# A change to a kernel

A Trainium2 kernel in Tile for eight cores. Each change is traced through the code before it is run; then its result is given, and at the end why.

## The inputs

From the reference program:

~~~python
D_MODEL = 1024
BATCH = 1
SEQ = 256
DEPTH = 2
N_MIXERS = 2
N_CONV_LAYERS = (DEPTH + 1) // 2
N_ATTN_LAYERS = DEPTH // 2
N_HEADS = 16
HEAD_DIM = D_MODEL // N_HEADS
MOBA_BLOCK = 256
MOBA_TOP_K = 3
Q_CHUNK = 64
CONV_WIDTH = 31
D_FF = 4 * D_MODEL
N_MOD = 6
EPS = 1e-6
kernel_name = "hybrid_conv_moba_adaln_trunk"
_drawn_inputs = setup_float32
def setup_float32(seed: int = 0) -> dict:
    key = jax.random.key(0)
    ks = iter(jax.random.split(key, 32))
    nrm = lambda shape, s: jax.random.normal(next(ks), shape, jnp.float32) * s
    D = D_MODEL
    return {
        "x": nrm((BATCH, SEQ, D), 1.0),
        "c": nrm((BATCH, D), 1.0),
        "ada_w": nrm((DEPTH, D, N_MOD * D), 0.5 * D ** -0.5),
        "ada_b": nrm((DEPTH, N_MOD * D), 0.02),
        "mix_norm_g": 1.0 + nrm((DEPTH, D), 0.1),
        "mlp_norm_g": 1.0 + nrm((DEPTH, D), 0.1),
        "conv_w_in": nrm((N_CONV_LAYERS, D, 2 * D), D ** -0.5),
        "conv_b_in": nrm((N_CONV_LAYERS, 2 * D), 0.02),
        "conv_dw": nrm((N_CONV_LAYERS, CONV_WIDTH, D), CONV_WIDTH ** -0.5),
        "conv_dw_b": nrm((N_CONV_LAYERS, D), 0.02),
        "conv_ln_g": 1.0 + nrm((N_CONV_LAYERS, D), 0.1),
        "conv_ln_b": nrm((N_CONV_LAYERS, D), 0.02),
        "conv_w_out": nrm((N_CONV_LAYERS, D, D), D ** -0.5),
        "conv_b_out": nrm((N_CONV_LAYERS, D), 0.02),
        "attn_w_qkv": nrm((N_ATTN_LAYERS, D, 3 * D), D ** -0.5),
        "attn_q_norm_g": 1.0 + nrm((N_ATTN_LAYERS, HEAD_DIM), 0.1),
        "attn_k_norm_g": 1.0 + nrm((N_ATTN_LAYERS, HEAD_DIM), 0.1),
        "attn_w_o": nrm((N_ATTN_LAYERS, D, D), D ** -0.5),
        "mlp_w1": nrm((DEPTH, D, D_FF), D ** -0.5),
        "mlp_w2": nrm((DEPTH, D_FF, D), D_FF ** -0.5),
    }
def setup_float32(seed=0):
    import zlib
    import numpy as np
    out = dict(_drawn_inputs(seed))
    spreads = {}
    factors = {'conv_b_in': 8.0,
     'conv_dw_b': 7.632,
     'conv_ln_b': 8.0,
     'conv_b_out': 8.0,
     'attn_q_norm_g': 8.0,
     'attn_k_norm_g': 6.435}
    for name, (base, spread) in spreads.items():
        noise = np.random.default_rng([zlib.crc32(name.encode()), seed]).standard_normal(out[name].shape)
        drawn = base * np.exp(spread * noise) if base else spread * noise
        out[name] = __import__('jax').numpy.asarray(drawn.astype(out[name].dtype))
    for name, factor in factors.items():
        out[name] = (out[name] * factor).astype(out[name].dtype)
    return out
def setup_inputs():
    return {k: jnp.asarray(v).astype(jnp.bfloat16) for k, v in setup_float32(0).items()}
~~~

## The kernel

This version passes the check below.

~~~python
import numpy as np
import ml_dtypes
import concourse.bass as bass
from concourse import mybir
from concourse.masks import make_identity
BF = mybir.dt.bfloat16
F32 = mybir.dt.float32
ALL = ("core_a", "core_b", "hbm")
A = mybir.ActivationFunctionType
OP = mybir.AluOpType
AX = mybir.AxisListType
ET = mybir.EngineType
G8 = [list(range(8))]
EPS = 1e-6
PIECES = ((0, 4), (4, 6), (6, 8))
def input_shard_spec():
    return {
        "c": (None, ALL),
        "ada_w": (None, ALL, None),
        "conv_dw": (None, None, ALL),
        "conv_dw_b": (None, ALL),
        "mlp_w1": (None, None, ALL),
        "mlp_w2": (None, ALL, None),
    }
def _alibi_rows():
    slopes = (2.0 ** (-8.0 * np.arange(1, 17) / 16)).astype(np.float32)
    full = slopes[:, None] * np.arange(256, dtype=np.float32)[None, :]
    parts, rest = [], full.copy()
    for _ in range(3):
        h = rest.astype(ml_dtypes.bfloat16)
        parts.append(h)
        rest = rest - h.astype(np.float32)
    rows = np.stack(parts, 0)
    return np.concatenate([rows[:, :, 0:128], rows], axis=2).reshape(3, 16 * 384)
def kernel(tc, ins, outs):
    nc = tc.nc
    P = 128
    with tc.sbuf_pool(name="sb", bufs=1) as sb, tc.psum_pool(name="psp", bufs=1) as psp:
        with tc.manual_schedule(engines={ET.SP, ET.PE, ET.DVE, ET.Activation, ET.Pool}):
            dst = {}
            def remote(name, shape, dt):
                dst[name] = sb.tile(shape, dt, name=name)
            for nme, n in (("maa", 16), ("mab", 24), ("mae", 8), ("maf", 16), ("mad", 24), ("mag", 8)):
                remote(nme, [P, 8, n], F32)
            for nme in ("ut", "ot"):
                remote(nme, [P, 8, 32], BF)
            for nme in "123":
                for i in range(2):
                    remote(f"hg{nme}{i}", [P, 4, 256], BF)
                remote("std" + nme, [P, 256], BF)
            remote("lnms", [P, 256], F32)
            remote("epsms", [P, 256], BF)
            for nme in "13":
                for i, (a, b) in enumerate(PIECES):
                    remote(f"rp{nme}{i}", [P, 8, 32 * (b - a)], BF)
            for i in range(3):
                remote(f"fin{i}", [P, 8, 256], BF)
            with tc.collective(replica_groups=G8, shared_outs=[t[:] for t in dst.values()], sems=len(dst)) as cc:
                _emit(tc, nc, ins, outs, sb, psp, P, dst, cc)
def _emit(tc, nc, ins, outs, sb, psp, P, dst, cc):
    V, S, T, G = nc.vector, nc.scalar, nc.tensor, nc.gpsimd
    def tile(shape, dt, name, tag=None):
        return sb.tile(shape, dt, name=name, tag=tag or name)
    cnt = [0]
    def psum(shape, dt, tag):
        cnt[0] += 1
        return psp.tile(shape, dt, tag=tag, name=f"{tag}_{cnt[0]}")
    free = list(cc.sems)
    def exchange(pieces):
        sent = []
        for d, s_, p, kind in pieces:
            sem = free.pop()
            sent.append((sem, cc.remote_dma_broadcast_einops(d, s_, remote_sem=sem, **{kind: p}), d))
        for sem, inc, d in sent:
            cc.wait_inc(sem, inc, acquire=[d])
    def gate(loads, ev):
        for ld in loads:
            tc.add_manual_dep(ld.ins, ev.ins.name, mybir.DependencyInfo(mybir.DependencyClass.Sync, mybir.DependencyReason.DATA), reason="pace loads")
    table = S.preload_act_table_set
    SILU, LNEXP, SIGM = "silu_and_others", "natural_log_exp_and_others", "sigmoid_and_others"
    adaw = tile([P, 2, 6144], BF, "adaw")
    def load_ada(l, j0, j1):
        return nc.sync.dma_start(out=adaw[:, l, j0 * P:j1 * P], in_=ins["ada_w"][l, :, j0 * P:j1 * P])
    load_ada(0, 0, 16)
    ct = tile([P, 1], BF, "ct")
    S.dma_start(out=ct[:], in_=ins["c"][0].rearrange("(p o) -> p o", o=1))
    table(SILU)
    va = tile([96, P], BF, "va")
    nc.sync.dma_start(out=va[:], in_=ins["ada_b"][:].rearrange("l (k p) -> (l k) p", p=P))
    vd = tile([31, P], BF, "vd")
    S.dma_start(out=vd[:], in_=ins["conv_dw"][0])
    vm = tile([17, P], BF, "vm")
    S.dma_start(out=vm[0:16, :], in_=ins["mix_norm_g"][:].rearrange("l (k p) -> (l k) p", p=P))
    xt = tile([P, 2, 1024], BF, "xt")
    for t in range(2):
        nc.sync.dma_start(out=xt[:, t, :], in_=ins["x"][0, t * P:(t + 1) * P, :])
    pid = nc.sync.partition_id()
    wci = tile([P, 8, 2, P], BF, "wci")
    def load_ci(q, h):
        src = ins["conv_w_in"][0].rearrange("(k p) (h n) -> p k h n", p=P, h=2)
        return nc.sync.dma_start(out=wci[:, 4 * q:4 * q + 4, h, :], in_=src[:, 4 * q:4 * q + 4, h, bass.ds(pid * 128, 128)])
    load_ci(0, 1)
    vi = tile([2, P], BF, "vi")
    nc.sync.dma_start(out=vi[:], in_=ins["conv_b_in"][0].rearrange("(h c) -> h c", h=2)[:, bass.ds(pid * 128, 128)])
    ident = tile([P, P], BF, "ident")
    make_identity(nc, ident[:])
    G.dma_start(out=vm[16:17, :], in_=ins["conv_dw_b"][:])
    vb = tile([48, P], BF, "vb")
    ones = tile([P, 256], BF, "ones")
    V.memset(ones[:], 1.0)
    plus8 = tile([P, 96], F32, "plus8")
    V.memset(plus8[:], 0.0)
    for c0 in (8, 32, 56, 80):
        V.memset(plus8[:, c0:c0 + 8], 0.125)
    onesm = tile([P, P], BF, "onesm")
    V.memset(onesm[:], 1.0 / 1024)
    bones = tile([P, P], BF, "bones")
    V.memset(bones[:], 0.0)
    V.memset(bones[0:64, 0:64], 1.0 / 64)
    V.memset(bones[64:128, 64:128], 1.0 / 64)
    epst = tile([P, 1], F32, "epst")
    V.memset(epst[:], EPS)
    lneps = tile([P, 1], F32, "lneps")
    V.memset(lneps[:], float(np.log(EPS)))
    esel = tile([P, P], BF, "esel")
    G.memset(esel[:], 0.0)
    G.memset(esel[0:1, :], 1.0)
    G.memset(esel[32:33, :], 1.0)
    upad = tile([P, 288], BF, "upad")
    V.memset(upad[:, 0:30], 0.0)
    V.memset(upad[:, 286:288], 0.0)
    dwc = tile([P, 32], BF, "dwc")
    V.memset(dwc[:, 31:32], 0.0)
    mst = tile([P, 32], BF, "mst")
    V.tensor_tensor(out=mst[:], in0=ident[:, 0:32], in1=ident[:, 32:64], op=OP.add)
    V.tensor_tensor(out=mst[:], in0=mst[:], in1=ident[:, 64:96], op=OP.add)
    V.tensor_tensor(out=mst[:], in0=mst[:], in1=ident[:, 96:128], op=OP.add)
    ones3 = tile([3, P], BF, "ones3")
    V.memset(ones3[:], 1.0)
    identf = tile([P, P], F32, "identf")
    V.tensor_copy(out=identf[:], in_=ident[:])
    pw = psum([P, 512], F32, "pW")
    def warm(n):
        for _ in range(n):
            T.matmul(pw[:, 0:256], lhsT=ones[:, 0:128], rhs=ones[:], start=True, stop=True)
    def rsqrt(out, in_):
        S.activation(out=out, in_=in_, func=A.Ln, bias=epst[0:in_.shape[0], :])
        return S.activation(out=out, in_=out, func=A.Exp, scale=-0.5)
    warm(12)
    cond = tile([P, 1], BF, "cond")
    S.activation(out=cond[:], in_=ct[:], func=A.Silu)
    table(LNEXP)
    pva = psum([P, 1024], BF, "pA")
    T.transpose(pva[:, 0:96], va[:], ident[0:96, 0:96])
    ab8 = tile([P, 96], F32, "ab8")
    V.scalar_tensor_tensor(out=ab8[:], in0=pva[:, 0:96], scalar=0.125, in1=plus8[:], op0=OP.mult, op1=OP.add)
    pvd = psum([P, 1024], BF, "pB")
    T.transpose(pvd[:, 0:31], vd[:], ident[0:31, 0:31])
    V.tensor_copy(out=dwc[:, 0:31], in_=pvd[:, 0:31])
    vmc = tile([P, 17], F32, "vmc")
    mixg = lambda l: vmc[:, l * 8:8 + l * 8]
    dwb = vmc[:, 16:17]
    dg = tile([P, 32, 32], BF, "dg")
    mods = tile([P, 96], F32, "mods")
    mod = lambda l, j: mods[:, l * 48 + j * 8:l * 48 + j * 8 + 8]
    mparts = {}
    def gemv(name, cols, tag):
        c0, c1 = cols
        n = c1 - c0
        pm = pw[:, 256:512] if tag is None else psum([P, 512], F32, tag)
        for i, c in enumerate(range(c0, c1)):
            l, j = c // 48, c % 48
            T.matmul(pm[:, i:i + 1], lhsT=adaw[:, l, j * P:(j + 1) * P], rhs=cond[:], start=True, stop=True)
        part = tile([P, n], F32, "mp" + name)
        ev = V.tensor_tensor(out=part[:], in0=pm[:, 0:n], in1=ab8[:, c0:c1], op=OP.add)
        allp = dst["ma" + name]
        mparts[name] = (allp, c0, n)
        return (allp[:], part[:], "R p f -> S p R f", "repeat"), ev
    def mods_sum(name):
        allp, c0, n = mparts[name]
        V.tensor_reduce(out=mods[:, c0:c0 + n], in_=allp[:].rearrange("p r f -> p f r"), axis=AX.X, op=OP.add)
    piece, ev = gemv("a", (0, 16), "pC")
    exchange([piece])
    lds = [load_ci(1, 1), load_ci(0, 0), load_ci(1, 0)]
    gate(lds[:1], ev)
    load_ada(0, 16, 40)
    xo = tile([32, 1024], BF, "xo")
    nc.sync.dma_start(out=xo[:], in_=ins["x"][0, bass.ds(pid * 32, 32), :])
    kb = tile([3, 768], BF, "kb")
    alibi_d = nc.inline_tensor(_alibi_rows(), name="alibi_rows")
    nc.sync.dma_start(out=kb[:], in_=alibi_d[:, bass.ds(pid * 768, 768)])
    wout = tile([P, 8, 1024], BF, "wout", "wo")
    def load_k(dst, src, q, n):
        return nc.sync.dma_start(out=dst[:, q * n:(q + 1) * n, :], in_=src.rearrange("(k p) n -> p k n", p=P)[:, q * n:(q + 1) * n, :])
    for q in range(2):
        load_k(wout, ins["conv_w_out"][0], q, 1)
    for q in range(2, 5):
        load_k(wout, ins["conv_w_out"][0], q, 1)
    cmask = tile([P, P], BF, "cmask")
    G.memset(cmask[:], 0.0)
    G.affine_select(out=cmask[:], in_=cmask[:], compare_op=OP.is_ge, fill=-1e30, base=0,
                    pattern=[[-1, P]], channel_multiplier=1)
    ptx = [psum([P, 4, 256], BF, "pD"), psum([P, 2, 256], BF, "pE"), psum([P, 2, 256], BF, "pG")]
    xT = lambda k: ptx[0][:, k, :] if k < 4 else ptx[k // 2 - 1][:, k % 2, :]
    pdw = psum([P, 32], F32, "pB")
    for g in range(4):
        for q in range(4):
            T.matmul(pdw[32 * q:32 * q + 32, 8 * g:8 * g + 8], lhsT=ident[:, 32 * g:32 * g + 32], rhs=dwc[:, q:32:4], start=True, stop=True, tile_position=(0, 32 * q))
    pvm = psum([P, 1024], BF, "pF")
    T.transpose(pvm[:, 0:17], vm[:], ident[0:17, 0:17])
    V.tensor_copy(out=vmc[:], in_=pvm[:, 0:17])
    dws = tile([P, 32], BF, "dws")
    V.tensor_copy(out=dws[:], in_=pdw[:])
    G.tensor_tensor(out=dg[:], in0=mst[:].unsqueeze(1).to_broadcast([P, 32, 32]), in1=dws[:].unsqueeze(2).to_broadcast([P, 32, 32]), op=OP.mult)
    kp = lambda nme: ins[nme][:].rearrange("l (k p) -> (l k) p", p=P)
    G.dma_start(out=vb[0:8, :], in_=kp("conv_ln_g"))
    G.dma_start(out=vb[8:16, :], in_=kp("conv_ln_b"))
    G.dma_start(out=vb[16:24, :], in_=kp("conv_b_out"))
    G.dma_start(out=vb[24:40, :], in_=kp("mlp_norm_g"))
    for i, nme in enumerate(("attn_q_norm_g", "attn_k_norm_g")):
        G.dma_start(out=vb[40 + i:41 + i, :].rearrange("o (h d) -> o h d", h=2), in_=ins[nme][:].unsqueeze(1).to_broadcast([1, 2, 64]))
    for t in range(2):
        for k in range(8):
            T.transpose(xT(k)[:, t * P:(t + 1) * P], xt[:, t, k * P:(k + 1) * P], ident[:])
    sq = tile([P, 3, 1024], BF, "sqx")
    ssx = tile([P, 3], F32, "ssx")
    rsx = tile([P, 2], F32, "rsx")
    S.activation(out=sq[:, 0, :], in_=xt[:, 0, :], func=A.Square, accum_out=ssx[:, 0:1])
    V.scalar_tensor_tensor(out=sq[:, 1, 0:512], in0=xt[:, 1, 512:1024], scalar=1.0, in1=xt[:, 1, 512:1024], op0=OP.mult, op1=OP.mult, accum_out=ssx[:, 2:3])
    S.activation(out=sq[:, 2, 0:512], in_=xt[:, 1, 0:512], func=A.Square, accum_out=ssx[:, 1:2])
    mods_sum("a")
    amul0 = tile([P, 8], F32, "amul0")
    V.tensor_tensor(out=amul0[:], in0=mod(0, 1), in1=mixg(0), op=OP.mult)
    shb0 = tile([P, 8], BF, "shb0")
    V.tensor_copy(out=shb0[:], in_=mod(0, 0))
    h0 = tile([P, 8, 256], BF, "h0")
    def evac0(k, eng):
        pt = xT(k)
        if eng is V:
            V.tensor_scalar(out=h0[:, k, :], in0=pt, scalar1=amul0[:, k:k + 1], scalar2=None, op0=OP.mult)
        else:
            S.activation(out=h0[:, k, :], in_=pt, func=A.Copy, scale=amul0[:, k:k + 1])
    evac0(0, V)
    V.tensor_tensor(out=ssx[:, 1:2], in0=ssx[:, 1:2], in1=ssx[:, 2:3], op=OP.add)
    rl_ = tile([P, 2], F32, "rlx")
    evac0(4, S)
    evac0(5, S)
    S.activation(out=rl_[:], in_=ssx[:, 0:2], func=A.Ln, bias=epst[:], scale=1.0 / 1024)
    S.activation(out=rsx[:], in_=rl_[:], func=A.Exp, scale=-0.5)
    table(SIGM)
    for k in (1, 2, 3, 6, 7):
        evac0(k, V)
    warm(2)
    pvi = psum([P, 1024], BF, "pA")
    T.transpose(pvi[:, 0:2], vi[:], ident[0:2, 0:2])
    pg = psum([P, 512], F32, "pF")
    prs = psum([P, 512], F32, "pC")
    for n, k in enumerate((0, 1, 2, 4, 5, 3, 6, 7)):
        if n == 6:
            for t in range(2):
                T.matmul(prs[:, t * P:(t + 1) * P], lhsT=rsx[:, t:t + 1].to_broadcast([P, P]), rhs=identf[:], start=True, stop=True)
        T.matmul(pg[:, 0:256], lhsT=wci[:, k, 1, :], rhs=h0[:, k, :], start=n == 0, stop=n == 7)
    pcs = [psum([P, 2], F32, "pD"), psum([P, 2], F32, "pE")]
    for h in (1, 0):
        for k in range(8):
            T.matmul(pcs[h][:, 0:1], lhsT=wci[:, k, h, :], rhs=shb0[:, k:k + 1], start=k == 0, stop=k == 7)
        if h == 1:
            pa = psum([P, 512], F32, "pG")
            for k in range(8):
                T.matmul(pa[:, 0:256], lhsT=wci[:, k, 0, :], rhs=h0[:, k, :], start=k == 0, stop=k == 7)
    bi = tile([P, 2], F32, "bi")
    V.tensor_copy(out=bi[:], in_=pvi[:, 0:2])
    cin = tile([P, 2], F32, "cin")
    V.tensor_tensor(out=cin[:, 1:2], in0=pcs[1][:, 0:1], in1=bi[:, 1:2], op=OP.add)
    rsb0 = tile([P, 256], F32, "rsb0")
    S.copy(out=rsb0[:], in_=prs[:, 0:256])
    gs = tile([P, 256], F32, "gs")
    V.tensor_tensor(out=gs[:], in0=pg[:, 0:256], in1=rsb0[:], op=OP.mult)
    sg = tile([P, 256], F32, "sg")
    S.activation(out=sg[:], in_=gs[:], func=A.Sigmoid, bias=cin[:, 1:2])
    table(LNEXP)
    as_ = tile([P, 256], F32, "as_")
    V.tensor_tensor(out=as_[:], in0=pa[:, 0:256], in1=rsb0[:], op=OP.mult)
    V.tensor_tensor(out=cin[:, 0:1], in0=pcs[0][:, 0:1], in1=bi[:, 0:1], op=OP.add)
    V.scalar_tensor_tensor(out=upad[:, 30:286], in0=as_[:], scalar=cin[:, 0:1], in1=sg[:], op0=OP.add, op1=OP.mult)
    u2 = tile([P, 256], BF, "u2")
    ut = dst["ut"]
    warm(3)
    ur = [tile([P, 284], BF, f"ur{g}") for g in range(4)]
    for g in range(4):
        pu = psum([P, 512], F32, ("pA", "pC", "pD", "pE")[g])
        for q in range(4):
            T.matmul(pu[32 * q:32 * q + 32, 0:284], lhsT=ident[:, 32 * g:32 * g + 32], rhs=upad[:, q:q + 284], start=True, stop=True, tile_position=(0, 32 * q))
        (S.copy if g % 2 == 0 else V.tensor_copy)(out=ur[g][:], in_=pu[:, 0:284])
    for hf in range(2):
        t0 = 128 * hf
        pc = psum([P, 512], F32, ("pF", "pG")[hf])
        for i in range(8):
            for g in range(4):
                T.matmul(pc[32 * g:32 * g + 32, 0:128], lhsT=dg[:, 8 * g + i, :], rhs=ur[g][:, 4 * i + t0:4 * i + t0 + 128], start=i == 0, stop=i == 7, tile_position=(0, 32 * g))
        if hf == 0:
            V.tensor_scalar(out=u2[:, 0:128], in0=pc[:, 0:128], scalar1=dwb, scalar2=None, op0=OP.add)
        else:
            evu = S.activation(out=u2[:, 128:256], in_=pc[:, 0:128], func=A.Identity, bias=dwb)
    piece, ev = gemv("b", (16, 40), "pC")
    exchange([(ut[:], u2[:].rearrange("p (s t) -> p s t", s=8), "R p S t -> S p R t", "rearrange"), piece])
    lds = [load_k(wout, ins["conv_w_out"][0], q, 1) for q in (5, 6, 7)]
    gate(lds[:1], evu)
    w1 = [tile([P, 8, 512], BF, "w1_0", "w1")]
    w2 = [tile([P, 4, 1024], BF, "w2_0", "w2")]
    [load_k(w1[0], ins["mlp_w1"][0], q, 4) for q in range(2)]
    bc = lambda ap, n=8: ap.unsqueeze(1).to_broadcast([P, n, 32])
    cb = lambda ap, n=8: ap.unsqueeze(2).to_broadcast([P, n, 32])
    usq = tile([P, 8, 32], BF, "usq")
    V.tensor_tensor(out=usq[:], in0=ut[:], in1=ut[:], op=OP.mult)
    pmean = psum([P, 512], F32, "pD")
    for k in range(8):
        T.matmul(pmean[:, 0:32], lhsT=onesm[:], rhs=ut[:, k, :], start=k == 0, stop=k == 7)
    psq = psum([P, 512], F32, "pE")
    for k in range(8):
        T.matmul(psq[:, 0:32], lhsT=onesm[:], rhs=usq[:, k, :], start=k == 0, stop=k == 7)
    pvb = psum([P, 1024], BF, "pA")
    T.transpose(pvb[:, 0:42], vb[0:42, :], ident[0:42, 0:42])
    pxo = psum([P, 8, 32], BF, "pB")
    for k in range(8):
        T.transpose(pxo[:, k, :], xo[:, k * P:(k + 1) * P], ident[0:32, 0:32])
    warm(16)
    msq = tile([P, 32], F32, "msq")
    S.activation(out=msq[:], in_=pmean[:, 0:32], func=A.Square)
    var = tile([P, 32], F32, "var")
    V.tensor_tensor(out=var[:], in0=psq[:, 0:32], in1=msq[:], op=OP.subtract)
    V.tensor_scalar(out=var[:], in0=var[:], scalar1=0.0, scalar2=None, op0=OP.max)
    d = tile([P, 8, 32], F32, "d")
    V.tensor_tensor(out=d[:], in0=ut[:], in1=bc(pmean[:, 0:32]), op=OP.subtract)
    vbc = tile([P, 42], F32, "vbc")
    V.tensor_copy(out=vbc[:], in_=pvb[:, 0:42])
    lng, lnb, bout = vbc[:, 0:8], vbc[:, 8:16], vbc[:, 16:24]
    mlpg = lambda l: vbc[:, 24 + l * 8:32 + l * 8]
    rln = tile([P, 32], F32, "rln")
    rsqrt(rln[:], var[:])
    table(SILU)
    V.tensor_tensor(out=d[:], in0=d[:], in1=cb(lng), op=OP.mult)
    z = tile([P, 8, 32], F32, "z")
    V.tensor_tensor(out=z[:], in0=d[:], in1=bc(rln[:]), op=OP.mult)
    V.tensor_tensor(out=z[:], in0=z[:], in1=cb(lnb), op=OP.add)
    xres = tile([P, 8, 32], F32, "xres")
    V.tensor_copy(out=xres[:], in_=pxo[:])
    qkg = tile([P, 1], F32, "qkg")
    V.scalar_tensor_tensor(out=qkg[:], in0=vbc[:, 40:41], scalar=0.125, in1=vbc[:, 41:42], op0=OP.mult, op1=OP.mult)
    vv = tile([P, 8, 32], BF, "vv")
    S.activation(out=vv[:], in_=z[:], func=A.Silu)
    table(LNEXP)
    def proj(w, rhs, xb, g1, amul, nm):
        g1A = tile([P, 8], F32, "g1A" + nm)
        V.tensor_tensor(out=g1A[:], in0=g1, in1=amul, op=OP.mult)
        xbA = tile([P, 8, 32], F32, "xbA" + nm)
        V.tensor_tensor(out=xbA[:], in0=xb[:], in1=cb(amul), op=OP.mult)
        py = [psum([P, 4, 32], F32, t) for t in ("pG", "pF")]
        xr = tile([P, 8, 32], F32, "x" + nm)
        xa = tile([P, 8, 32], BF, "xa" + nm)
        tmp = tile([P, 8, 32], F32, "tm" + nm)
        for i in range(2):
            for m in range(4 * i, 4 * i + 4):
                for k in range(8):
                    T.matmul(py[i][:, m % 4, :], lhsT=w[:, k, m * P:(m + 1) * P], rhs=rhs[:, k, :], start=k == 0, stop=k == 7)
        sl = [slice(0, 4), slice(4, 8)]
        for i, s in enumerate(sl):
            V.tensor_tensor(out=tmp[:, s, :], in0=py[i][:], in1=cb(g1A[:, s], 4), op=OP.mult)
            if i == 1:
                V.tensor_tensor(out=xr[:, sl[0], :], in0=py[0][:], in1=cb(g1[:, sl[0]], 4), op=OP.mult)
            ev = V.tensor_tensor(out=xa[:, s, :], in0=tmp[:, s, :], in1=xbA[:, s, :], op=OP.add)
        V.tensor_tensor(out=xr[:, sl[1], :], in0=py[1][:], in1=cb(g1[:, sl[1]], 4), op=OP.mult)
        for i, s in enumerate(sl):
            V.tensor_tensor(out=xr[:, s, :], in0=xr[:, s, :], in1=xb[:, s, :], op=OP.add)
        return xr, xa, ev
    def send(xr, xa, nm, tag, fill, log=None):
        s2 = tile([P, 8, 32], BF, "s2" + nm)
        for i in range(2):
            S.activation(out=s2[:, 4 * i:4 * i + 4, :], in_=xr[:, 4 * i:4 * i + 4, :], func=A.Square)
        fill()
        ps = psum([P, 512], F32, tag)
        for k in range(8):
            T.matmul(ps[:, 0:32], lhsT=onesm[:], rhs=s2[:, k, :], start=k == 0, stop=k == 7)
        ln = tile([P, 32], F32, "ln" + nm)
        S.activation(out=ln[:], in_=ps[:, 0:32], func=A.Ln, bias=epst[:])
        st = tile([P, 32], BF, "st" + nm)
        ev = S.activation(out=st[:], in_=ln[:], func=A.Exp, scale=0.5)
        hg = [dst[f"hg{nm}{i}"] for i in range(2)]
        std = dst["std" + nm]
        if log is not None:
            em = tile([P, 32], F32, "em")
            S.activation(out=em[:], in_=ln[:], func=A.Exp, bias=lneps[:])
            eb = tile([P, 32], BF, "eb")
            V.tensor_copy(out=eb[:], in_=em[:])
            ev = V.tensor_tensor(out=eb[32:64, :], in0=em[32:64, :], in1=eb[32:64, :], op=OP.subtract)
        rt = lambda t: t[:].rearrange("p (r t) -> p r t", r=8)
        exchange([(hg[i][:].rearrange("p k (r t) -> p k r t", r=8), xa[:, 4 * i:4 * i + 4, :], "R p k t -> S p k R t", "repeat") for i in range(2)]
                 + [(rt(std), st[:], "R p t -> S p R t", "repeat")]
                 + ([(rt(dst["epsms"]), eb[:], "R p t -> S p R t", "repeat"), (rt(log), ln[:], "R p t -> S p R t", "repeat")] if log is not None else []))
        if log is not None:
            return hg, std, ev, None, None
        ms = tile([P, 32], F32, "ms" + nm)
        V.tensor_scalar(out=ms[:], in0=ps[:, 0:32], scalar1=EPS, scalar2=None, op0=OP.add)
        inv = tile([P, 32], F32, "inv" + nm)
        V.reciprocal(out=inv[:], in_=ms[:])
        xm = tile([P, 8, 32], F32, "xm" + nm)
        V.tensor_tensor(out=xm[:], in0=xr[:], in1=bc(ms[:]), op=OP.mult)
        xh = tile([P, 2, 8, 32], BF, "xh" + nm)
        V.tensor_copy(out=xh[:, 0], in_=xm[:])
        V.tensor_tensor(out=xh[:, 1], in0=xm[:], in1=xh[:, 0], op=OP.subtract)
        return hg, std, ev, xh, inv
    def shift(sh, nm):
        shb = tile([P, 8], BF, "shb" + nm)
        V.tensor_copy(out=shb[:], in_=sh)
        return shb
    def shift_cols(pr_, shb, w, n, k0, k1):
        for k in range(k0, k1):
            for m in range(n):
                T.matmul(pr_[:, m:m + 1], lhsT=w(k, m), rhs=shb[:, k:k + 1], start=k == 0 and m == 0, stop=k == 7 and m == n - 1)
    def diag(pr_, n, nm):
        dm = tile([P, n, P], BF, "dm" + nm)
        V.tensor_tensor(out=dm[:], in0=ident[:].unsqueeze(1).to_broadcast([P, n, P]), in1=pr_[:, 0:n].unsqueeze(2).to_broadcast([P, n, P]), op=OP.mult)
        return dm
    def mlp_up(l, hg, std, shb, psh, nm, mid):
        pms = [psum([P, 512], F32, t) for t in ("pA", "pB", "pE", "pF")]
        hid = [tile([P, 256], BF, f"hid{nm}{m}") for m in range(4)]
        rl = [tile([P, 256], BF, f"rl{nm}{m}") for m in range(4)]
        for kh in range(2):
            for m in range(4):
                for k in range(4):
                    T.matmul(pms[m][:, 0:256], lhsT=w1[l][:, kh * 4 + k, m * P:(m + 1) * P], rhs=hg[kh][:, k, :], start=kh == 0 and k == 0, stop=False)
                if kh == 1:
                    T.matmul(pms[m][:, 0:256], lhsT=dm[:, m, :], rhs=std[:], start=False, stop=True)
            if kh == 0:
                shift_cols(psh, shb, lambda k, m: w1[l][:, k, m * P:(m + 1) * P], 4, 4, 8)
                dm = diag(psh, 4, nm)
                mid()
        for m in range(4):
            if m % 2 == 0:
                S.activation(out=rl[m][:], in_=pms[m][:, 0:256], func=A.Relu)
            else:
                V.tensor_scalar(out=rl[m][:], in0=pms[m][:, 0:256], scalar1=0.0, scalar2=None, op0=OP.max)
            V.tensor_tensor(out=hid[m][:], in0=rl[m][:], in1=rl[m][:], op=OP.mult)
        return hid
    def mlp_down(l, hid, nm, xm, during, between, half):
        g2 = mod(l, 5)
        hp = [tile([P, 8, b - a, 32], BF, f"hp{nm}{i}") for i, (a, b) in enumerate(PIECES)]
        po = [psum([P, 512], F32, t) for t in ("pC", "pD", "pG", "pA", "pB", "pE", "pF")]
        po.append(psum([P, 512], F32, "pC"))
        slot = lambda m: po[m][:, 0:256]
        def evac(m):
            i = [i for i, (a, b) in enumerate(PIECES) if a <= m < b][0]
            src = slot(m).rearrange("p (s t) -> p s t", s=8)
            dst = hp[i][:, :, m - PIECES[i][0], :]
            if m % 2 == 0:
                return S.activation(out=dst, in_=src, func=A.Copy, scale=g2[:, m:m + 1])
            return V.tensor_scalar(out=dst, in0=src, scalar1=g2[:, m:m + 1], scalar2=None, op0=OP.mult)
        extra, evs = [], []
        for ms_ in ((0, 1), (2,), (3,), (4,), (5,), (6,), (7,)):
            for k in range(4):
                for m in ms_:
                    T.matmul(slot(m), lhsT=w2[l][:, k, m * P:(m + 1) * P], rhs=hid[k][:], start=k == 0, stop=k == 3)
            for m in ms_:
                evs.append(evac(m))
            if 3 in ms_:
                extra = during()
        rp = [dst[f"rp{nm}{i}"] for i in range(3)]
        exchange(extra + [(rp[i][:], hp[i][:].rearrange("p s m t -> p s (m t)"), "R p S f -> S p R f", "rearrange") for i in range(3)])
        prs_ = []
        for i, (a, b) in enumerate(PIECES):
            prs_.append(psum([P, b - a, 32], F32, ("pD", "pB", "pA")[i]))
            for h in range(2):
                T.matmul(prs_[i][:].rearrange("p m t -> p (m t)"), lhsT=ident[:], rhs=xm[:, h, a:b, :].rearrange("p m t -> p (m t)"), start=h == 0, stop=False)
        for i, (a, b) in enumerate(PIECES):
            for r in range(8):
                T.matmul(prs_[i][:].rearrange("p m t -> p (m t)"), lhsT=ident[:], rhs=rp[i][:, r, :], start=False, stop=r == 7)
            half(i, slice(a, b), prs_[i])
            between(i)
        return evs
    mods_sum("b")
    amul1 = tile([P, 8], F32, "amul1")
    V.tensor_tensor(out=amul1[:], in0=mod(0, 4), in1=mlpg(0), op=OP.mult)
    shb1 = shift(mod(0, 3), "1")
    gb = tile([P, 8], F32, "gb")
    V.tensor_tensor(out=gb[:], in0=mod(0, 2), in1=bout, op=OP.mult)
    xb = tile([P, 8, 32], F32, "xb")
    V.tensor_tensor(out=xb[:], in0=xres[:], in1=cb(gb[:]), op=OP.add)
    x1, xa1, ev = proj(wout, vv, xb, mod(0, 2), amul1[:], "1")
    lds = [load_ada(0, 40, 48), load_k(w2[0], ins["mlp_w2"][0], 0, 2)]
    gate(lds[:1], ev)
    psh1 = psum([P, 512], F32, "pC")
    def fill1():
        warm(8)
        shift_cols(psh1, shb1, lambda k, m: w1[0][:, k, m * P:(m + 1) * P], 4, 0, 4)
        warm(1)
    hg1, std1, ev, xm1, inv1 = send(x1, xa1, "1", "pD", fill1)
    wqkv = tile([P, 8, 3, P], BF, "wqkv")
    def load_qkv(h, k0=0, k1=8):
        src = ins["attn_w_qkv"][0, :, bass.ds(pid * 128 + h * 1024, 128)].rearrange("(k p) n -> p k n", p=P)
        return nc.sync.dma_start(out=wqkv[:, k0:k1, h, :], in_=src[:, k0:k1, :])
    lds = [load_k(w2[0], ins["mlp_w2"][0], 1, 2)]
    gate(lds[:1], ev)
    def mid1():
        piece, ev = gemv("e", (40, 48), None)
        lds = [load_ada(1, 0, 16), load_qkv(0), load_qkv(1)]
        gate(lds[:1], ev)
        exchange([piece])
    hid = mlp_up(0, hg1, std1, shb1, psh1, "1", mid1)
    mods_sum("e")
    amul2 = tile([P, 8], F32, "amul2")
    shb2 = tile([P, 8], BF, "shb2")
    inva = tile([P, 8, 32], F32, "inva")
    x2 = tile([P, 8, 32], F32, "x2")
    xa2 = tile([P, 8, 32], BF, "xa2")
    def during2():
        piece, ev = gemv("f", (48, 64), None)
        return [piece]
    psc = []
    evh = {}
    def between2(i):
        if i == 1:
            psc.extend(psum([P, 512], F32, t) for t in ("pF", "pG"))
            for i in range(2):
                T.matmul(psc[i][:, 0:256], lhsT=ones3[:], rhs=kb[:, i * 384 + 128:(i + 1) * 384], start=True, stop=False)
                T.matmul(psc[i][:, 128:256], lhsT=ident[:], rhs=cmask[:], start=False, stop=False)
    def half2(i, s, pr):
        n = s.stop - s.start
        if i == 0:
            mods_sum("f")
            V.tensor_tensor(out=amul2[:], in0=mod(1, 1), in1=mixg(1), op=OP.mult)
            V.tensor_tensor(out=inva[:], in0=bc(inv1[:]), in1=cb(amul2[:]), op=OP.mult)
        evh[i] = V.tensor_tensor(out=xa2[:, s, :], in0=pr[:], in1=inva[:, s, :], op=OP.mult)
        V.tensor_tensor(out=x2[:, s, :], in0=pr[:], in1=bc(inv1[:], n), op=OP.mult)
        if i == 0:
            V.tensor_copy(out=shb2[:], in_=mod(1, 0))
    mlp_down(0, hid, "1", xm1, during2, between2, half2)
    gate([load_qkv(2, 0, 4)], evh[2])
    dmqk = []
    def fill2():
        psh2 = psum([P, 512], F32, "pE")
        shift_cols(psh2, shb2, lambda k, m: wqkv[:, k, m, :], 2, 0, 8)
        dmqk.append(diag(psh2, 2, "2"))
        warm(4)
    hg2, std2, ev, _, _ = send(x2, xa2, "2", "pC", fill2, log=dst["lnms"])
    wo = tile([P, 8, 1024], BF, "wo", "wo")
    lds = [load_qkv(2, 4, 8)] + [load_ada(1, j, j + 8) for j in (16, 24, 32)] + [load_k(wo, ins["attn_w_o"][0], q, 1) for q in range(8)]
    gate(lds[:1], ev)
    w1.append(tile([P, 8, 512], BF, "w1_1", "w1"))
    w2.append(tile([P, 4, 1024], BF, "w2_1", "w2"))
    epsb = dst["epsms"]
    pqk = [psum([P, 512], F32, t) for t in ("pA", "pB", "pC")]
    pss = [psum([P, 512], F32, t) for t in ("pD", "pE")]
    sqk = [tile([P, 256], BF, f"sqk{h}") for h in range(2)]
    qk = [tile([P, 256], BF, f"qk{h}") for h in range(2)]
    rqk = [tile([P, 256], F32, f"rqk{h}") for h in range(2)]
    vch = tile([P, 256], BF, "vch")
    vt = tile([P, 256], BF, "vt")
    def up(h, kh):
        for k in range(4):
            T.matmul(pqk[h][:, 0:256], lhsT=wqkv[:, kh * 4 + k, h, :], rhs=hg2[kh][:, k, :], start=kh == 0 and k == 0, stop=False)
    def up_shift(h, dm):
        T.matmul(pqk[h][:, 0:256], lhsT=dm, rhs=std2[:], start=False, stop=True)
    up(0, 0)
    up(1, 0)
    up(0, 1)
    up_shift(0, dmqk[0][:, 0, :])
    up(1, 1)
    up_shift(1, dmqk[0][:, 1, :])
    up(2, 0)
    for h in range(2):
        T.matmul(pss[h][:, 0:256], lhsT=esel[:], rhs=epsb[:], start=True, stop=False)
    for h in range(2):
        S.activation(out=sqk[h][:], in_=pqk[h][:, 0:256], func=A.Square)
        T.matmul(pss[h][:, 0:256], lhsT=bones[:], rhs=sqk[h][:], start=False, stop=True)
    pshv = pw[:, 256:512]
    shift_cols(pshv, shb2, lambda k, m: wqkv[:, k, 2, :], 1, 0, 8)
    dmv = diag(pshv, 1, "v")
    up(2, 1)
    up_shift(2, dmv[:, 0, :])
    for h in range(2):
        S.activation(out=rqk[h][:], in_=pss[h][:, 0:256], func=A.Ln)
    for h in range(2):
        S.activation(out=rqk[h][:], in_=rqk[h][:], func=A.Exp, scale=-0.5)
    rsb2 = tile([P, 256], F32, "rsb2")
    S.activation(out=rsb2[:], in_=dst["lnms"][:], func=A.Exp, scale=-0.5)
    V.scalar_tensor_tensor(out=qk[0][:], in0=pqk[0][:, 0:256], scalar=qkg[:], in1=rqk[0][:], op0=OP.mult, op1=OP.mult)
    V.tensor_tensor(out=qk[1][:], in0=pqk[1][:, 0:256], in1=rqk[1][:], op=OP.mult)
    V.tensor_tensor(out=vch[:], in0=pqk[2][:, 0:256], in1=rsb2[:], op=OP.mult)
    pss0 = [psum([P, P], F32, t) for t in ("pA", "pB")]
    for i in range(2):
        T.matmul(pss0[i][:], lhsT=ones3[:], rhs=kb[:, i * 384:i * 384 + 128], start=True, stop=False)
        T.matmul(pss0[i][:], lhsT=ident[:], rhs=cmask[:], start=False, stop=False)
    hd = lambda i: slice(64 * i, 64 * i + 64)
    for i in range(2):
        T.matmul(psc[i][:, 0:256], lhsT=qk[0][hd(i), 128:256], rhs=qk[1][hd(i), :], start=False, stop=True)
    for i in range(2):
        T.matmul(pss0[i][:], lhsT=qk[0][hd(i), 0:128], rhs=qk[1][hd(i), 0:128], start=False, stop=True)
    pvt = psum([P, 1024], BF, "pC")
    for t in range(2):
        T.transpose(pvt[:, t * P:(t + 1) * P], vch[:, t * P:(t + 1) * P], ident[:])
    nmx = [tile([P, 1], F32, f"nmx{j}") for j in range(4)]
    sm = [tile([P, 1], F32, f"sm{j}") for j in range(4)]
    rsm = [tile([P, 1], F32, f"rsm{j}") for j in range(4)]
    work = [(0, 256), (1, 256), (0, 128), (1, 128)]
    pb = [tile([P, n], BF, f"pb{j}") for j, (_, n) in enumerate(work)]
    pbn = [tile([P, n], BF, f"pbn{j}") for j, (_, n) in enumerate(work)]
    ptt = [tile([P, n], BF, f"ptt{j}") for j, (_, n) in enumerate(work)]
    scores = [psc[0][:, 0:256], psc[1][:, 0:256], pss0[0][:], pss0[1][:]]
    pt = [psum([P, 1024], BF, t) for t in ("pD", "pE", "pF", "pG")]
    def rowmax(j):
        return V.tensor_reduce(out=nmx[j][:], in_=scores[j], axis=AX.X, op=OP.max, negate=True)
    def normalise(j):
        V.reciprocal(out=rsm[j][:], in_=sm[j][:])
        V.tensor_scalar(out=pbn[j][:], in0=pb[j][:], scalar1=rsm[j][:], scalar2=None, op0=OP.mult)
        for b0 in range(0, work[j][1], P):
            T.transpose(pt[j][:, b0:b0 + P], pbn[j][:, b0:b0 + P], ident[:])
    for j in range(4):
        evm = rowmax(j)
        S.activation(out=pb[j][:], in_=scores[j], func=A.Exp, bias=nmx[j][:], accum_out=sm[j][:])
    V.tensor_copy(out=vt[:], in_=pvt[:, 0:256])
    piece, evd = gemv("d", (64, 88), None)
    exchange([piece])
    for j in range(4):
        normalise(j)
    S.copy(out=ptt[0][:], in_=pt[0][:, 0:256])
    S.copy(out=ptt[1][:], in_=pt[1][:, 0:256])
    V.tensor_copy(out=ptt[2][:], in_=pt[2][:, 0:128])
    V.tensor_copy(out=ptt[3][:], in_=pt[3][:, 0:128])
    vs = lambda t, i: vt[:, t * 128 + 64 * i:t * 128 + 64 * i + 64]
    po = [psum([P, 512], F32, t) for t in ("pA", "pB")]
    for i in range(2):
        T.matmul(po[0][hd(i), 0:128], lhsT=vs(0, i), rhs=ptt[i][:, 0:128], start=True, stop=False)
        T.matmul(po[0][hd(i), 0:128], lhsT=vs(1, i), rhs=ptt[i][:, 128:256], start=False, stop=True)
    for i in range(2):
        T.matmul(po[1][hd(i), 0:128], lhsT=vs(0, i), rhs=ptt[2 + i][:], start=True, stop=True)
    ob = tile([P, 256], BF, "ob")
    S.copy(out=ob[:, 128:256], in_=po[0][:, 0:128])
    ev = V.tensor_copy(out=ob[:, 0:128], in_=po[1][:, 0:128])
    ot = dst["ot"]
    exchange([(ot[:], ob[:].rearrange("p (s t) -> p s t", s=8), "R p S t -> S p R t", "rearrange")])
    mods_sum("d")
    shb3 = shift(mod(1, 3), "3")
    amul3 = tile([P, 8], F32, "amul3")
    V.tensor_tensor(out=amul3[:], in0=mod(1, 4), in1=mlpg(1), op=OP.mult)
    warm(6)
    lds = [load_k(w1[1], ins["mlp_w1"][1], q, 2) for q in range(4)]
    gate(lds[:1], evm)
    gate(lds[1:], ev)
    x3, xa3, evx = proj(wo, ot, x2, mod(1, 2), amul3[:], "3")
    psh3 = psum([P, 512], F32, "pC")
    def fill3():
        warm(4)
        shift_cols(psh3, shb3, lambda k, m: w1[1][:, k, m * P:(m + 1) * P], 4, 0, 4)
        warm(3)
    hg3, std3, ev, xm3, inv3 = send(x3, xa3, "3", "pD", fill3)
    lds = [load_ada(1, 40, 48)] + [load_k(w2[1], ins["mlp_w2"][1], q, 2) for q in range(2)]
    gate(lds[:1], evx)
    gate(lds[1:2], ev)
    def mid3():
        piece, ev = gemv("g", (88, 96), None)
        exchange([piece])
    hid = mlp_up(1, hg3, std3, shb3, psh3, "3", mid3)
    mods_sum("g")
    x4 = tile([P, 8, 32], BF, "x4")
    fo = tile([P, 2, P], BF, "fo")
    PART = (slice(0, 64), slice(64, 96), slice(96, 128))
    def half4(i, s, pr):
        V.tensor_tensor(out=x4[:, s, :], in0=pr[:], in1=bc(inv3[:], s.stop - s.start), op=OP.mult)
    def rows(i):
        s = slice(*PIECES[i])
        pf = psum([P, 2, P], BF, ("pF", "pG", "pE")[i])
        for k in range(s.start, s.stop):
            g, j = k // 2, k % 2
            T.transpose(pf[32 * g:32 * g + 32, j, :], x4[:, k, :], ident[:], tile_position=(0, 32 * g))
        V.tensor_copy(out=fo[PART[i]], in_=pf[PART[i]])
    mlp_down(1, hid, "3", xm3, lambda: [], lambda i: [[], [0, 1], [2]][i] and [rows(j) for j in [[], [0, 1], [2]][i]], half4)
    fin = [dst[f"fin{i}"] for i in range(3)]
    ov = outs[0][0].rearrange("(r t) (g f) -> g t r f", t=32, g=4)
    exchange([(fin[i][PART[i]], fo[PART[i]].rearrange("p j c -> p (j c)"), "R p f -> S p R f", "repeat") for i in range(3)])
    for g in range(4):
        (nc.sync if g % 2 == 0 else nc.scalar).dma_start(out=ov[g], in_=fin[max(0, g - 1)][32 * g:32 * g + 32])
~~~

## The check

Each version is built for the chip and then run in the instruction-level simulator with its race detector on. The run must end, and the outputs must be finite and agree with the reference within bounds. A version can fail by a data race, a semaphore race, a deadlock, NaN or inf, wrong values, a read of memory that it has not written, or a refusal by the build. The simulator fills memory that was never written with NaN and refuses most reads of bytes that still belong to an earlier tile. Tile gives a tile its slot at its first write; tiles of one tag take their slots in the order in which the code first writes them, while other ready work may be reordered; a deadlock over slots is found when the kernel is built. The race detector takes semaphore waits and drains, with what follows from them, as order. Queue order serves between TensorE's matmuls and transposes, except in the row-tile case below; on another engine it does not order a compute instruction's write after an earlier compute instruction's read, whatever the distance. It also counts as data races, when nothing orders them, two engines on one PSUM bank and 32-partition quadrant, reads included; two matmuls from different row tiles of one tiling mode into one bank and quadrant; and two Pool instructions in which different Q7 cores both read or both write the same 16 partitions, the cores being counted from each operand's start partition. A wait on an engine's compute instruction covers its earlier compute instructions. Most reads of SBUF or PSUM bytes last written under another tensor's name are refused, padding included.

## Change 1, to the kernel above

~~~diff
--- before.py
+++ after.py
@@ -384,7 +384,7 @@
         ln = tile([P, 32], F32, "ln" + nm)
         S.activation(out=ln[:], in_=ps[:, 0:32], func=A.Ln, bias=epst[:])
         st = tile([P, 32], BF, "st" + nm)
-        ev = S.activation(out=st[:], in_=ln[:], func=A.Exp, scale=0.5)
+        evst = ev = S.activation(out=st[:], in_=ln[:], func=A.Exp, scale=0.5)
         hg = [dst[f"hg{nm}{i}"] for i in range(2)]
         std = dst["std" + nm]
         if log is not None:
@@ -398,7 +398,7 @@
                  + [(rt(std), st[:], "R p t -> S p R t", "repeat")]
                  + ([(rt(dst["epsms"]), eb[:], "R p t -> S p R t", "repeat"), (rt(log), ln[:], "R p t -> S p R t", "repeat")] if log is not None else []))
         if log is not None:
-            return hg, std, ev, None, None
+            return hg, std, ev, evst
         ms = tile([P, 32], F32, "ms" + nm)
         V.tensor_scalar(out=ms[:], in0=ps[:, 0:32], scalar1=EPS, scalar2=None, op0=OP.add)
         inv = tile([P, 32], F32, "inv" + nm)
@@ -429,11 +429,12 @@
             for m in range(4):
                 for k in range(4):
                     T.matmul(pms[m][:, 0:256], lhsT=w1[l][:, kh * 4 + k, m * P:(m + 1) * P], rhs=hg[kh][:, k, :], start=kh == 0 and k == 0, stop=False)
+                if kh == 0 and m == 1:
+                    shift_cols(psh, shb, lambda k, m: w1[l][:, k, m * P:(m + 1) * P], 4, 4, 8)
+                    dm = diag(psh, 4, nm)
                 if kh == 1:
                     T.matmul(pms[m][:, 0:256], lhsT=dm[:, m, :], rhs=std[:], start=False, stop=True)
             if kh == 0:
-                shift_cols(psh, shb, lambda k, m: w1[l][:, k, m * P:(m + 1) * P], 4, 4, 8)
-                dm = diag(psh, 4, nm)
                 mid()
         for m in range(4):
             if m % 2 == 0:
@@ -442,7 +443,7 @@
                 V.tensor_scalar(out=rl[m][:], in0=pms[m][:, 0:256], scalar1=0.0, scalar2=None, op0=OP.max)
             V.tensor_tensor(out=hid[m][:], in0=rl[m][:], in1=rl[m][:], op=OP.mult)
         return hid
-    def mlp_down(l, hid, nm, xm, during, between, half):
+    def mlp_down(l, hid, nm, xm, during, pre, between, half):
         g2 = mod(l, 5)
         hp = [tile([P, 8, b - a, 32], BF, f"hp{nm}{i}") for i, (a, b) in enumerate(PIECES)]
         po = [psum([P, 512], F32, t) for t in ("pC", "pD", "pG", "pA", "pB", "pE", "pF")]
@@ -460,6 +461,8 @@
             for k in range(4):
                 for m in ms_:
                     T.matmul(slot(m), lhsT=w2[l][:, k, m * P:(m + 1) * P], rhs=hid[k][:], start=k == 0, stop=k == 3)
+            if 7 in ms_:
+                pre()
             for m in ms_:
                 evs.append(evac(m))
             if 3 in ms_:
@@ -515,6 +518,10 @@
     def during2():
         piece, ev = gemv("f", (48, 64), None)
         return [piece]
+    def pre2():
+        mods_sum("f")
+        V.tensor_tensor(out=amul2[:], in0=mod(1, 1), in1=mixg(1), op=OP.mult)
+        V.tensor_copy(out=shb2[:], in_=mod(1, 0))
     psc = []
     evh = {}
     def between2(i):
@@ -526,25 +533,26 @@
     def half2(i, s, pr):
         n = s.stop - s.start
         if i == 0:
-            mods_sum("f")
-            V.tensor_tensor(out=amul2[:], in0=mod(1, 1), in1=mixg(1), op=OP.mult)
             V.tensor_tensor(out=inva[:], in0=bc(inv1[:]), in1=cb(amul2[:]), op=OP.mult)
         evh[i] = V.tensor_tensor(out=xa2[:, s, :], in0=pr[:], in1=inva[:, s, :], op=OP.mult)
         V.tensor_tensor(out=x2[:, s, :], in0=pr[:], in1=bc(inv1[:], n), op=OP.mult)
-        if i == 0:
-            V.tensor_copy(out=shb2[:], in_=mod(1, 0))
-    mlp_down(0, hid, "1", xm1, during2, between2, half2)
-    gate([load_qkv(2, 0, 4)], evh[2])
+    evs = mlp_down(0, hid, "1", xm1, during2, pre2, between2, half2)
+    for ld, ev in ((load_ada(1, 16, 20), evs[3]), (load_qkv(2, 0, 4), evs[5]), (load_qkv(2, 4, 8), evh[0]), (load_ada(1, 20, 28), evh[2])):
+        gate([ld], ev)
     dmqk = []
     def fill2():
         psh2 = psum([P, 512], F32, "pE")
         shift_cols(psh2, shb2, lambda k, m: wqkv[:, k, m, :], 2, 0, 8)
         dmqk.append(diag(psh2, 2, "2"))
         warm(4)
-    hg2, std2, ev, _, _ = send(x2, xa2, "2", "pC", fill2, log=dst["lnms"])
+    hg2, std2, ev, evst = send(x2, xa2, "2", "pC", fill2, log=dst["lnms"])
     wo = tile([P, 8, 1024], BF, "wo", "wo")
-    lds = [load_qkv(2, 4, 8)] + [load_ada(1, j, j + 8) for j in (16, 24, 32)] + [load_k(wo, ins["attn_w_o"][0], q, 1) for q in range(8)]
-    gate(lds[:1], ev)
+    lds = [load_ada(1, 28, 32), load_ada(1, 32, 40)]
+    gate(lds[:1], evst)
+    gate(lds[1:], ev)
+    lds += [load_k(wo, ins["attn_w_o"][0], q, 1) for q in range(8)]
+    for i in range(4, len(lds)):
+        gate([lds[i]], lds[i - 3])
     w1.append(tile([P, 8, 512], BF, "w1_1", "w1"))
     w2.append(tile([P, 4, 1024], BF, "w2_1", "w2"))
     epsb = dst["epsms"]
@@ -644,7 +652,6 @@
     V.tensor_tensor(out=amul3[:], in0=mod(1, 4), in1=mlpg(1), op=OP.mult)
     warm(6)
     lds = [load_k(w1[1], ins["mlp_w1"][1], q, 2) for q in range(4)]
-    gate(lds[:1], evm)
     gate(lds[1:], ev)
     x3, xa3, evx = proj(wo, ot, x2, mod(1, 2), amul3[:], "3")
     psh3 = psum([P, 512], F32, "pC")
@@ -673,7 +680,7 @@
             g, j = k // 2, k % 2
             T.transpose(pf[32 * g:32 * g + 32, j, :], x4[:, k, :], ident[:], tile_position=(0, 32 * g))
         V.tensor_copy(out=fo[PART[i]], in_=pf[PART[i]])
-    mlp_down(1, hid, "3", xm3, lambda: [], lambda i: [[], [0, 1], [2]][i] and [rows(j) for j in [[], [0, 1], [2]][i]], half4)
+    mlp_down(1, hid, "3", xm3, lambda: [], lambda: None, lambda i: [[], [0, 1], [2]][i] and [rows(j) for j in [[], [0, 1], [2]][i]], half4)
     fin = [dst[f"fin{i}"] for i in range(3)]
     ov = outs[0][0].rearrange("(r t) (g f) -> g t r f", t=32, g=4)
     exchange([(fin[i][PART[i]], fo[PART[i]].rearrange("p j c -> p (j c)"), "R p f -> S p R f", "repeat") for i in range(3)])
~~~

### Trace

1. The diff, hunk by hunk.
 - `send`: the name `evst` is added for the Exp that writes `st`. The `log` return now has four values.
 - `mlp_up`: `shift_cols` for k 4..7 and `diag` move from after the four m groups of kh 0 to after m = 1. This touches `psh` (tag pC), `dm` and `w1[l]`.
 - `mlp_down`: a new argument `pre` is called after the matmuls of m = 7 and before `evac(7)`.
 - `pre2`: takes `mods_sum("f")`, `amul2` and `shb2` out of `half2`. It touches `dst["maf"]`, `mods`, `amul2` and `shb2`.
 - Loads: `load_ada(1, 16, 20)`, `load_qkv(2, ...)` and `load_ada(1, 20, 28)` are placed after `mlp_down` with gates. The rest, with `wo`, follow `send` with chained gates.
 - `gate(lds[:1], evm)` is removed before the layer 1 `w1` loads.
 - The second `mlp_down` call passes `lambda: None`.

2. `send`. The only call with `log` unpacks `hg2, std2, ev, evst`, which is four values. The calls with "1" and "3" pass no log and reach the five-value return. `ev` still ends as the `eb` subtract in the log case. This closes on the return line.

3. `mlp_up`. Does the earlier shift break an accumulation group? `psh` lies in pC, while `pms` lies in pA, pB, pE and pF. The group in pC was opened in the fill function by `start=k == 0 and m == 0`, and k = 4..7 adds to it, with `stop` at k = 7, m = 3. The open groups of `pms[0]` and `pms[1]` are in other banks, so no `first_mm` clears their bits; the Trainium skill's PSUM page limits the clear to the bank and quadrants written.
 While the PE goes on to m = 2 in pE, DVE reads pC in `diag`: different banks, no collision. `mid()` then writes `pw[:, 256:512]`, again another bank. `dm` is written before its first use at kh = 1.
 The lambda parameters k and m are its own, so the outer m stays 1. The weights read are `w1[l][:, 4..7]`, which the same tile's loads write. This closes.

4. `pre2`, in code order. Who writes `maf` before `mods_sum("f")` reads it? The loop of `mlp_down` runs `ms_` = (0, 1), (2,), (3,), (4,), (5,), (6,), (7,).
 - First trip, (0, 1): matmuls, `evac(0)`, `evac(1)`; no call to `pre` or `during`.
 - Trip (3,): matmuls, `evac(3)`, then `extra = during()`. `during2` runs `gemv("f", (48, 64), None)`: 16 matmuls into `pw`, then DVE writes the local `mpf`. It only returns the tuple `(allp[:], part[:], ...)`. Nothing is sent here.
 - Trip (7,): matmuls, then `pre()`, hence `V.tensor_reduce(out=mods[:, 48:64], in_=maf ...)`, then `evac(7)`.
 - After the loop: `exchange(extra + [...])`. Only here does `cc.remote_dma_broadcast_einops` send the "f" piece, and only here does `cc.wait_inc(sem, inc, acquire=[d])` take `maf`.

5. Could an earlier write fill `maf`? It is created by `remote("maf", [P, 8, 16], F32)` under its own tag. "f" is gathered once, in `during2`. No memset touches it. Listing it in `shared_outs` opens it to remote writes but moves no values. So in program order its reduce precedes every wait for its only writer.

6. Could the wait still reach DVE in time through something else? `manual_schedule` lists DVE, so the reduce stays where the code puts it. Its operand has no acquire in front of it, so nothing makes it wait for the eight remote pieces. Previously `half2` ran after `exchange`, so the `wait_inc` with `acquire=[d]` stood before the reduce. The move took the read away from that wait.

7. What does the reduce see? The send could in principle be issued once `mpf` is ready, near m = 3, if its queue is free and it is not held behind the read of its own `maf`. In code order, from there to `pre` are four trips of four matmuls of 256 columns: 16 × about 110 ns, or 1.8 µs at most. The Trainium skill's DMA page gives a plain DMA a fixed cost of about 2 µs, mostly the receipt; for a broadcast to eight cores it states no smaller figure. So at least part of the bytes is likely absent at the read, and those still hold the fill for unwritten memory.
 If a peer's write lands early, the read and that write are still unordered, which is a data race on any schedule. If the read were let through, the NaN fill would also run through `mods`, `amul2` and `xa2`.

8. The other operands of `pre2`. `mixg(1)` is in `vmc`, written early. `mod(1, 1)` and `mod(1, 0)` are columns 56..63 and 48..55 of `mods`, exactly those the early reduce writes, so the fault spreads to `amul2` and `shb2`.

9. Loads. Are the ada columns complete? `gemv("d", (64, 88))` needs j = 16..39: 16..19, 20..27, 28..31 and 32..39 are loaded. wqkv part 2 gets k 0..3 and 4..7. `evs` holds m = 0..7 in order, so `evs[3]` and `evs[5]` exist. `evh[0]` and `evh[2]` are set by `half2`.
 The `wo` chain: `lds` has 2 + 8 = 10 entries, and i = 4..9 gates on i - 3 = 1..6. Each points backward, so there is no cycle. `wo` shares its tag with `wout`, last read in `proj` "1", long before.

10. The removed `evm` gate. `load_k(w1[1], ..., 0, 2)` still waits for the slot of `w1[0]`, whose last readers are the first `mlp_up`. `evm` is now unused, which does no harm.

11. Weighing. The shift move and the loads close. The deciding fault is step 4: `mods_sum("f")` inside `pre2` reads `maf` before `exchange` sends it or waits for it. Two failures follow: a read of never-written bytes, and a race with the peers' writes. The read likely comes first in time, so the forecast is a read of unwritten memory, with the data race next and NaN after it.

Verdict before the run: it reads memory that it has not written, or goes out of bounds (chance of passing: 3 in 100).

### Result

The version read memory that it had not written, or went out of bounds.

~~~text
concourse.bass_interp.WorkerFailure: Worker process crashed during simulation: 1 (exit code 1), 2 (exit code 1), 4 (exit code 1), 5 (exit code 1), 7 (exit code 1)
Worker 1 raised RuntimeError: Attempt to read data for sbuf tensor maf_105 (id: 9) accessed memory that's uninitialized
(The other workers' errors are in this exception's `raised`, and on stderr.)
~~~

## Trying a fix

Step 4 found this fault. `maf_105` in worker 1's line is `dst["maf"]`, which `mods_sum("f")` in `pre2` reads before its exchange; workers 1, 2, 4, 5 and 7 crashed. Exchanging "f" inside `during2` puts the send and the acquiring wait before that read and keeps the early reduce.

~~~diff
--- before.py
+++ after.py
@@ -518,5 +518,6 @@
     def during2():
         piece, ev = gemv("f", (48, 64), None)
-        return [piece]
+        exchange([piece])
+        return []
     def pre2():
         mods_sum("f")
~~~

`during2` runs after the evacuation of m = 3 and `pre` at m = 7, so the reduce now waits for all 16 counts on `maf`. One exchange moves, so the semaphore total stays. The send needs only `mpf`, which precedes the reduce on every core, so no cycle appears. `mid1` already exchanges "e" this way. The remaining risk is a second fault hidden behind the first, in the moved loads, their chained gates or the earlier `diag`. Chance of passing: 88 in 100.

The patched version passed the check.

The pass confirms that sending "f" and naming `maf` in `acquire=` before `pre2` removes the uninitialized read; the patched version was not run on a chip. The patch cures the fault and keeps the early reduce. In exchange `evac(7)` now stands on DVE behind a wait for the peers' "f" pieces. Moving all three lines of `pre2` back into `half2` would also mend it, but would take back part of the change; moving `mods_sum("f")` alone would leave `amul2` and `shb2` reading columns of `mods` before they are written. The moved shift and load gates passed only together with the rest.

## Why change 1 failed

`cc.wait_inc(sem, inc, acquire=[d])` executes nothing by itself: it makes this core's later reads and writes of `d` wait for the count, not the earlier ones. Before the change `half2` ran after `exchange`, so the same reduce was a later read and waited.

A chip would be harmed, by the code: wherever a piece had not landed, the reduce would add whatever bytes lie in SBUF, and `amul2` and `shb2` would carry them on (not run).

The trace in hindsight. Step 4 decided it, by setting `pre()` on trip (7,) before `exchange(extra + [...])`; step 5 found no other writer and step 6 no wait, and all three hold. The numbers recount: 16 `gemv` matmuls, columns 48 to 63, 16 × about 110 ns = 1.8 µs, `lds` of 10 entries, gates on 1 to 6. Step 7's early issue of the send and its arrival time were a guess; the result shows that bytes of `maf` had not landed when worker 1 read them. The data race it ranked second was not reported; the patched version does not have it, because the acquire now precedes the read.

To carry over. When a reduction of gathered pieces is moved earlier, check that the exchange which sends them and names their buffer in `acquire=` is still traced before it; a `wait_inc` reached later protects no earlier read.
